# A change to a kernel

A Trainium2 kernel in Tile for eight cores. Each change is traced through the code before it is run; then its result is given, and at the end why.

## The inputs

From the reference program:

~~~python
D_MODEL = 1024
BATCH = 1
SEQ = 1024
DEPTH = 2
N_MIXERS = 2
N_GLA = (DEPTH + 1) // 2
N_DIFF = DEPTH // 2
GLA_HEADS = 4
GLA_DK = D_MODEL // 2
GLA_DV = D_MODEL
GLA_HK = GLA_DK // GLA_HEADS
GLA_HV = GLA_DV // GLA_HEADS
GLA_GATE_RANK = 16
GLA_TAU = 16.0
GLA_CHUNK = 64
DIFF_HEADS = 8
DIFF_HEAD_DIM = D_MODEL // (2 * DIFF_HEADS)
Q_BLOCK = 128
D_FF = -(-8 * D_MODEL // (3 * 256)) * 256
NORM_EPS = 1e-6
SUBLN_EPS = 1e-5
kernel_name = "hybrid_gla_diffattn_swiglu"
_drawn_inputs = setup_float32
def setup_float32(seed: int = 0) -> dict:
    key = jax.random.key(0)
    ks = jax.random.split(key, 20)
    D = D_MODEL
    def w(k, shape, fan_in):
        return jax.random.normal(k, shape, jnp.float32) * fan_in ** -0.5
    def gain(k, shape):
        return 1.0 + 0.02 * jax.random.normal(k, shape, jnp.float32)
    gla_in_w = 2 * GLA_DK + 2 * GLA_DV
    return {
        "x": jax.random.normal(ks[0], (BATCH, SEQ, D), jnp.float32),
        "gla_w_in": w(ks[1], (N_GLA, D, gla_in_w), D),
        "gla_w_gate_a": w(ks[2], (N_GLA, D, GLA_GATE_RANK), D),
        "gla_w_gate_b": w(ks[3], (N_GLA, GLA_GATE_RANK, GLA_DK), GLA_GATE_RANK),
        "gla_b_gate": 0.1 * jax.random.normal(ks[4], (N_GLA, GLA_DK), jnp.float32),
        "gla_norm": gain(ks[5], (N_GLA, GLA_HV)),
        "gla_w_out": w(ks[6], (N_GLA, GLA_DV, D), GLA_DV),
        "diff_w_in": w(ks[7], (N_DIFF, D, 3 * D), D),
        "diff_lam_q1": 0.1 * jax.random.normal(ks[8], (N_DIFF, DIFF_HEAD_DIM), jnp.float32),
        "diff_lam_k1": 0.1 * jax.random.normal(ks[9], (N_DIFF, DIFF_HEAD_DIM), jnp.float32),
        "diff_lam_q2": 0.1 * jax.random.normal(ks[10], (N_DIFF, DIFF_HEAD_DIM), jnp.float32),
        "diff_lam_k2": 0.1 * jax.random.normal(ks[11], (N_DIFF, DIFF_HEAD_DIM), jnp.float32),
        "diff_norm": gain(ks[12], (N_DIFF, 2 * DIFF_HEAD_DIM)),
        "diff_w_out": w(ks[13], (N_DIFF, D, D), D),
        "norm_mixer": gain(ks[14], (DEPTH, D)),
        "norm_ffn": gain(ks[15], (DEPTH, D)),
        "ffn_w_in": w(ks[16], (DEPTH, D, 2 * D_FF), D),
        "ffn_w_out": w(ks[17], (DEPTH, D_FF, D), D_FF),
        "norm_final": gain(ks[18], (D,)),
    }
def setup_float32(seed=0):
    import zlib
    import numpy as np
    out = dict(_drawn_inputs(seed))
    spreads = {}
    factors = {'gla_norm': 3.797,
     'diff_lam_k1': 8.0,
     'diff_lam_q2': 8.0,
     'diff_norm': 6.419,
     'norm_ffn': 2.761,
     'norm_final': 2.902}
    for name, (base, spread) in spreads.items():
        noise = np.random.default_rng([zlib.crc32(name.encode()), seed]).standard_normal(out[name].shape)
        drawn = base * np.exp(spread * noise) if base else spread * noise
        out[name] = __import__('jax').numpy.asarray(drawn.astype(out[name].dtype))
    for name, factor in factors.items():
        out[name] = (out[name] * factor).astype(out[name].dtype)
    return out
def setup_inputs():
    return {k: jnp.asarray(v).astype(jnp.bfloat16) for k, v in setup_float32(0).items()}
~~~

## The kernel

This version passes the check below. Parts that the changes do not touch are left out, as marked.

~~~python
import math
import ml_dtypes
import numpy as np
from concourse import bass, mybir
from concourse.libnrt import ArmIdentity
from concourse.masks import make_identity
from concourse.replica_groups import get_dma_mask_from_physical
BF = mybir.dt.bfloat16
F32 = mybir.dt.float32
ACT = mybir.ActivationFunctionType
ALU = mybir.AluOpType
AX = mybir.AxisListType
GROUPS = [list(range(8))]
LAMBDA_INIT = 0.8 - 0.6 * math.exp(-0.3)
F0 = 256
F1 = 96
def input_shard_spec():
    return {"x": (None, ("core_a", "core_b", "hbm"), None)}
def kernel(tc, ins, outs):
    nc = tc.nc
    out = outs[0]
    pid = nc.sync.partition_id()
    from contextlib import ExitStack
    with ExitStack() as ctx:
        cpool = ctx.enter_context(tc.sbuf_pool(name="consts", bufs=1))
        wpool = ctx.enter_context(tc.sbuf_pool(name="weights", bufs=1))
        apool = ctx.enter_context(tc.sbuf_pool(name="acts", bufs=1))
        ptp = ctx.enter_context(tc.psum_pool(name="ptp", bufs=1))
# ... lines 29 to 33 left out
        def psum_layout(**bufs):
            pstack.close()
            for nme, n in bufs.items():
                mm[nme] = pstack.enter_context(tc.psum_pool(name=f"ps_{nme}", bufs=n, reuse_waits="tile"))
        def bank(dt=F32, shape=None):
            return mm["bank"].tile(shape or [128, 512], dt, name="bank", tag="bank")
        psum_layout(bank=7)
        wsrc = cpool.tile([128, 512], BF, name="wsrc")
        nc.vector.memset(wsrc[:], 0.5)
        def warm(n):
            ps = bank()
            for i in range(n):
                nc.tensor.matmul(ps[:], lhsT=wsrc[:, 0:128], rhs=wsrc[:], start=(i == 0), stop=(i == n - 1))
        warm(5)
        eye = np.eye(128, dtype=np.float32)
        tri_ki = np.triu(np.ones((128, 128), np.float32))
        neg_qk = np.where(np.tril(np.ones((128, 128))) > 0, 0.0, -1e30).astype(np.float32)
        cstb_np = np.concatenate([eye, neg_qk, neg_qk.T, tri_ki], axis=1).astype(ml_dtypes.bfloat16)
        cstb_d = nc.inline_tensor(np.ascontiguousarray(cstb_np))
        cst_d = nc.inline_tensor(np.ascontiguousarray(eye))
        halves = np.zeros((8, 128, 2), np.float32)
        halves[4:, :, 0] = 1.0
        halves[:4, :, 1] = 1.0
        flag_d = nc.inline_tensor(halves)
        cstb = cpool.tile([128, 512], BF, name="cstb")
        vrow = cpool.tile([16, 128], BF, name="vrow")
        nc.scalar.dma_start(out=vrow[:], in_=ins["norm_mixer"].rearrange("a (k p) -> (a k) p", p=128))
        cst = cpool.tile([128, 128], F32, name="cst")
        ident_f = cst[:, 0:128]
        eyeb = cpool.tile([128, 128], BF, name="eyeb")
        ident = eyeb[:]
        make_identity(nc, ident)
        negqk = cstb[:, 128:256]
        negkq = cstb[:, 256:384]
        tri = cstb[:, 384:512]
        def sync_load(out, in_, gate=None):
            ld = nc.sync.dma_start(out=out, in_=in_)
            if gate is not None:
                tc.add_manual_dep(
                    ld.ins,
                    gate.ins.name,
                    mybir.DependencyInfo(mybir.DependencyClass.Sync, mybir.DependencyReason.DATA),
                    reason="weights queue behind the exchange",
                )
            return ld
        xraw = cpool.tile([128, 1024], BF, name="xraw")
        nc.sync.dma_start(out=xraw[:, 0:256], in_=ins["x"][0][:, 0:256])
        nc.sync.dma_start(out=xraw[:, 256:1024], in_=ins["x"][0][:, 256:1024])
        NM = 16
        NV = 20
        vrow2 = cpool.tile([NV, 128], BF, name="vrow2")
        half = pid // 4
        head = pid % 4
        gw = ins["gla_w_in"][0].rearrange("(k p) c -> p k c", p=128)
        wga = wpool.tile([128, 8, 16], BF, name="wga")
        nc.scalar.dma_start(out=wga[:], in_=ins["gla_w_gate_a"][0].rearrange("(k p) c -> p k c", p=128))
        wk = wpool.tile([128, 8, 128], BF, name="wk")
        nc.sync.dma_start(out=wk[:], in_=gw[:, :, bass.ds(head * 128 + 512, 128)])
        flag = cpool.tile([128, 2], F32, name="flag")
        nc.sync.dma_start(out=flag[:], in_=flag_d[bass.ds(pid, 1)].rearrange("o p f -> (o p) f"))
        nc.sync.dma_start(out=vrow2[19:20, :], in_=ins["gla_b_gate"][:, bass.ds(head * 128, 128)])
        wb = wpool.tile([16, 128], BF, name="wb")
        nc.sync.dma_start(out=wb[:], in_=ins["gla_w_gate_b"][0][:, bass.ds(head * 128, 128)])
        nc.sync.dma_start(out=vrow2[0:16, :], in_=ins["norm_ffn"].rearrange("a (k p) -> (a k) p", p=128))
        nc.sync.dma_start(out=vrow2[16:17, :], in_=ins["diff_norm"][:, :])
        nc.sync.dma_start(out=vrow2[17:19, :], in_=ins["gla_norm"].rearrange("a (k p) -> (a k) p", p=128))
        wq = wpool.tile([128, 8, 128], BF, name="wq")
        wv = wpool.tile([128, 8, 256], BF, name="wv")
        wr = wpool.tile([128, 8, 256], BF, name="wr")
        wo_gla = wpool.tile([128, 8, 1024], BF, name="wo_gla", tag="womix")
        dw = ins["diff_w_in"][0].rearrange("(k p) c -> p k c", p=128)
        wdq = wpool.tile([128, 8, 128], BF, name="wdq")
        wdk = wpool.tile([128, 8, 128], BF, name="wdk")
        wdv = wpool.tile([128, 8, 128], BF, name="wdv")
        lam_in = cpool.tile([128, 4, 64], BF, name="lam_in")
        gfin = cpool.tile([128, 1024], BF, name="gfin")
        def load_ffn_in(layer, gate):
            w = ins["ffn_w_in"][layer].rearrange("(k p) c -> p k c", p=128)
            w0 = wpool.tile([128, 8, 2, F0], BF, name=f"fin0_{layer}", tag="fin0")
            w1 = wpool.tile([128, 8, 2, F1], BF, name=f"fin1_{layer}", tag="fin1")
            for u in range(2):
                sync_load(w0[:, :, u, :], w[:, :, bass.ds(pid * 352 + u * 2816, F0)], gate)
            for u in range(2):
                sync_load(w1[:, :, u, :], w[:, :, bass.ds(pid * 352 + u * 2816 + F0, F1)], gate)
            return w0, w1
        def load_ffn_out(layer, t, parts, gate):
            w = ins["ffn_w_out"][layer]
            for r in parts:
                if r < 8:
# ... lines 123 to 137 left out
        ones_f = cpool.tile([128, 128], F32, name="ones_f")
        nc.vector.memset(ones_f[:], 1.0)
        mhalf = cpool.tile([128, 8], F32, name="mhalf")
        nc.vector.memset(mhalf[:], -0.5)
        vcol = cpool.tile([128, NM + NV], F32, name="vcol")
        vps = bank(BF, shape=[128, NM])
        dnorm = cpool.tile([128, 1], F32, name="dnorm")
        nbg = cpool.tile([128, 1], F32, name="nbg")
        def more_vectors():
            vps = ptp.tile([128, NV], BF, name="vps2", tag="tp")
            nc.tensor.transpose(vps[:], vrow2[:], ident[0:NV, 0:NV])
            return vps
        def spread_vectors(vps):
            nc.vector.tensor_copy(vcol[:, NM : NM + NV], vps[:])
            nc.vector.tensor_scalar(nbg[:], vcol[:, 35:36], -1.0, None, ALU.mult)
            nc.vector.tensor_scalar(dnorm[:], vcol[:, 32:33], 1.0 - LAMBDA_INIT, None, ALU.mult)
        def rsqrt(out_ap, in_ap, n, eps):
            nc.gpsimd.tensor_scalar(out_ap, in_ap, 1.0 / n, eps, ALU.mult, ALU.add)
            nc.gpsimd.tensor_tensor(out_ap, out_ap, mhalf[:, 0 : out_ap.shape[-1]], ALU.pow)
        class Gather:
            pass
        phys = {a.logical: a.pa for a in (ArmIdentity(k, n=128) for k in range(128))}
        class Peers:
            def __init__(self, arm):
                self.arm = arm
                self.rank = arm.logical % 8
                self.base = arm.logical - self.rank
            def engines(self, src, dst):
                return get_dma_mask_from_physical(phys[self.base + src].phys, phys[self.base + dst].phys)
            def send(self, cc, out_ap, in_ap, sem, dst, local=None):
                cc.remote_dma(
                    out_ap,
                    in_ap,
                    remote_sem=sem,
                    local_sem=local,
                    pid=phys[self.base + dst].pnc,
                    routing_id=self.arm.pa.rid,
                    dma_engine_mask=self.engines(self.rank, dst),
                )
            def inc(self, srcs):
                return sum(self.engines(r, self.rank).bit_count() for r in srcs)
            def sent(self, dsts):
                return sum(self.engines(self.rank, r).bit_count() for r in dsts)
            def others(self):
                return [self.rank ^ i for i in (1, 2, 3, 0)]
            def group(self):
                g = self.rank - self.rank % 4
                return range(g, g + 4)
        def each_core():
            for arm in tc.SwitchCoreId(engines=[mybir.EngineType.Pool], n=128):
                yield Peers(arm)
        def norm_gather(idx, pieces, produce, finish, gcol, with_rows, mid=None, early=None):
            g = Gather()
            starts = [sum(pieces[:i]) for i in range(len(pieces))]
            where = {k0 + j: (i, j) for i, k0 in enumerate(starts) for j in range(pieces[i])}
            np_ = len(pieces)
            ss = apool.tile([128, np_], F32, name=f"ss{idx}", tag="ss")
            junk = apool.tile([128, 512], BF, name=f"sqj{idx}", tag="sqj")
            xt = apool.tile([128, 8 * 8 * 128], BF, name=f"xt{idx}", tag="xt")
# ... lines 197 to 199 left out
            ]
            npay = 129 if with_rows else 1
            pay = apool.tile([128, npay], F32, name=f"pay{idx}", tag="pay")
            pall = apool.tile([128, 8, npay], F32, name=f"pall{idx}", tag="pall")
            g.ks = [list(range(k0, k0 + n)) for k0, n in zip(starts, pieces)]
            g.tok = lambda k, t: dests[where[k][0]][:, t, where[k][1], :]
            g.mov = lambda k, hh: dests[where[k][0]][:, 4 * hh : 4 * hh + 4, where[k][1], :]
            behind = lambda: None
            with tc.collective(
                replica_groups=GROUPS, shared_outs=[xt[:], pall[:]], sems=np_ + 1
            ) as cc:
                produce(0, 0)
                produce(0, 1)
                for h, (k0, n) in enumerate(zip(starts, pieces)):
# ... lines 214 to 217 left out
                    behind = after
                    if early is not None and h + 1 == np_:
                        early(g)
                    tp = ptp.tile([128, n, 128], BF, name=f"tp{idx}_{h}", tag="tp")
                    for kk in range(n):
                        nc.tensor.transpose(tp[:, kk, :], xb[:, kk * 128 : kk * 128 + 128], ident)
                    if h + 1 < np_:
                        produce(h + 1, 1)
                    nc.scalar.activation(junk[:, 0 : n * 128], xb, ACT.Square, accum_out=ss[:, h : h + 1])
                    mine = apool.tile([128, n, 128], BF, name=f"mine{idx}_{h}", tag=f"mine{h}")
                    c = gcol + k0
                    nc.vector.tensor_tensor(
                        mine[:],
                        tp[:],
                        vcol[:, c : c + n].rearrange("p (n o) -> p n o", o=1).broadcast_to([128, n, 128]),
                        ALU.mult,
                    )
                    inc = cc.remote_dma_broadcast_einops(
                        dests[h].rearrange("p r k t -> p r (k t)"),
                        mine[:].rearrange("p k t -> p (k t)"),
                        remote_sem=cc.sems[h],
                        repeat="R p f -> S p R f",
                    )
                    cc.wait_inc(cc.sems[h], inc, acquire=[dests[h]])
                behind()
                g.piece_trigger = cc.last_trigger
                if mid is not None:
                    mid(g)
                tot = apool.tile([128, 1], F32, name=f"tot{idx}", tag="tot")
                nc.vector.reduce_sum(tot[:], ss[:], axis=AX.X)
                rcol = pay[:, npay - 1 : npay]
                rsqrt(rcol, tot[:], 1024, 1e-6)
                if with_rows:
                    diag = apool.tile([128, 128], F32, name=f"diag{idx}", tag="diag")
                    nc.vector.tensor_scalar(diag[:], ident_f, rcol, None, ALU.mult)
                    rp = ptp.tile([128, 128], F32, name=f"rp{idx}", tag="tp")
                    nc.tensor.matmul(rp[:], lhsT=ones_f[:], rhs=diag[:], start=True, stop=True)
                    nc.vector.tensor_copy(pay[:, 0:128], rp[:])
                inc = cc.remote_dma_broadcast_einops(
                    pall[:], pay[:], remote_sem=cc.sems[np_], repeat="R p f -> S p R f"
                )
                cc.wait_inc(cc.sems[np_], inc, acquire=[pall[:]])
            g.trigger = cc.last_trigger
            g.pall = pall
            g.own = rcol
            g.rcol = lambda t: pall[:, t, npay - 1 : npay]
            g.rows = lambda a, b: pall[:, a:b, 0:128]
            return g
        gstack = ExitStack()
        gpool = gstack.enter_context(tc.sbuf_pool(name="gla", bufs=1))
        rmask = gpool.tile([128, 4, 128], BF, name="rmask")
        Ko = gpool.tile([128, 4, 128], BF, name="Ko")
        A = gpool.tile([128, 4, 128], BF, name="A")
        nc.gpsimd.memset(rmask[:], 1.0)
        nc.gpsimd.memset(rmask[:, :, 0:1], 0.0)
        nc.gpsimd.memset(Ko[:, :, 64:128], 0.0)
        nc.gpsimd.memset(A[:, :, 0:64], 0.0)
        spj = gpool.tile([128, 1], F32, name="spj")
        nc.scalar.activation(spj[:], mhalf[:, 0:1], ACT.Square)
        x0 = gpool.tile([128, 4, 4, 256], BF, name="x0")
        tok = lambda k, t: x0[:, k // 2, t, (k % 2) * 128 : (k % 2) * 128 + 128]
        mov = lambda k: x0[:, k // 2, :, (k % 2) * 128 : (k % 2) * 128 + 128]
        pay0 = gpool.tile([128, 1], F32, name="pay0")
        pall0 = gpool.tile([128, 8, 1], F32, name="pall0")
        ss0 = gpool.tile([128, 2], F32, name="ss0")
        tot0 = gpool.tile([128, 1], F32, name="tot0")
        sq0 = gpool.tile([128, 768], BF, name="sq0")
        with tc.collective(replica_groups=GROUPS, shared_outs=[x0[:], pall0[:]], sems=6) as cc:
            mine = []
            for p in range(4):
                tp = bank(BF, shape=[128, 2, 128])
                for kk in range(2):
                    k = 2 * p + kk
                    nc.tensor.transpose(tp[:, kk, :], xraw[:, k * 128 : k * 128 + 128], ident)
                if p == 0:
                    nc.tensor.transpose(vps[:], vrow[:], ident[0:NM, 0:NM])
                    nc.vector.tensor_copy(vcol[:, 0:NM], vps[:])
                m = gpool.tile([128, 2, 128], BF, name=f"mine0_{p}")
                nc.vector.tensor_tensor(
                    m[:],
                    tp[:],
                    vcol[:, 2 * p : 2 * p + 2].rearrange("p (n o) -> p n o", o=1).broadcast_to([128, 2, 128]),
                    ALU.mult,
                )
                mine.append(m)
            warm(8)
            nc.scalar.activation(sq0[:, 0:256], xraw[:, 0:256], ACT.Square, accum_out=ss0[:, 0:1])
            nc.scalar.activation(sq0[:], xraw[:, 256:1024], ACT.Square, accum_out=ss0[:, 1:2])
            nc.scalar.activation(spj[:], mhalf[:, 0:1], ACT.Softplus)
            nc.vector.reduce_sum(tot0[:], ss0[:], axis=AX.X)
            for peer in each_core():
                for p in range(4):
                    for dst in peer.others():
                        peer.send(
                            cc, x0[:, p, peer.rank % 4, :], mine[p][:].rearrange("p k t -> p (k t)"), cc.sems[p], dst, cc.sems[5]
                        )
                for p in range(4):
                    cc.wait_inc(cc.sems[p], peer.inc(peer.group()), acquire=[x0[:, p]])
                cc.wait_inc(cc.sems[5], 4 * peer.sent(peer.group()), acquire_for_writing=[m[:] for m in mine])
            nc.gpsimd.tensor_scalar(pay0[:], tot0[:], 1.0 / 1024, 1e-6, ALU.mult, ALU.add)
            paid = nc.gpsimd.tensor_tensor(pay0[:], pay0[:], mhalf[:, 0:1], ALU.pow)
            inc = cc.remote_dma_broadcast_einops(
                pall0[:], pay0[:], remote_sem=cc.sems[4], repeat="R p f -> S p R f"
            )
            cc.wait_inc(cc.sems[4], inc, acquire=[pall0[:]])
            begun = cc.last_trigger
        sync_load(wv[:], gw[:, :, bass.ds(head * 256 + 1024, 256)], paid)
        sync_load(wq[:], gw[:, :, bass.ds(head * 128, 128)], begun)
        sync_load(wr[:], gw[:, :, bass.ds(head * 256 + 2048, 256)], begun)
        sync_load(cstb[:, 128:512], cstb_d[:, 128:512], begun)
        sync_load(cst[:], cst_d[:, :], begun)
        for j in range(2):
            sync_load(
                wo_gla[:, 4 * j : 4 * j + 4, :],
                ins["gla_w_out"][0][j * 512 : j * 512 + 512, :].rearrange("(k p) c -> p k c", p=128),
                begun,
            )
        fout = wpool.tile([128, 22, 1024], BF, name="fout_0", tag="fout")
        def fview(t):
            return t[:].rearrange("p c l -> p (c l)")
        S16 = 1.0 / 16.0
        BIG = 1e36
        Sin = gpool.tile([128, 256], BF, name="Sin")
        scc = ctx.enter_context(ExitStack())
        oTm = apool.tile([128, 4, 256], BF, name="oTm", tag="oT")
        ssr = apool.tile([128, 4], F32, name="ssr")
        cc = scc.enter_context(tc.collective(replica_groups=GROUPS, shared_outs=[Sin[:], oTm[:], ssr[:]], sems=4))
        zp = bank(shape=[128, 4, 16])
        kp = bank(shape=[128, 4, 128])
        def project(ps, w, ks_):
            for k in ks_:
                nc.tensor.matmul(ps[:], lhsT=w[:, k, :], rhs=mov(k), start=(k == 0), stop=(k == 7))
        for p in range(4):
            for k in (2 * p, 2 * p + 1):
                for t in range(4):
                    nc.tensor.matmul(
                        zp[:, t, :], lhsT=tok(k, t), rhs=wga[:, k, :], start=(k == 0 and t == 0), stop=(k == 7 and t == 3)
                    )
            if p < 3:
                project(kp, wk, range(2 * p, 2 * p + 2))
            if p == 2:
                vv = more_vectors()
                warm(2)
        rl = gpool.tile([128, 4, 1], F32, name="rl")
        rhi = gpool.tile([128, 4, 1], F32, name="rhi")
        nc.vector.tensor_scalar(rhi[:], pall0[:, 4:8], flag[:, 0:1], None, ALU.mult)
        nc.vector.scalar_tensor_tensor(rl[:], pall0[:, 0:4], flag[:, 1:2], rhi[:], ALU.mult, ALU.add)
        zb = gpool.tile([128, 4, 16], BF, name="zb")
        nc.vector.tensor_tensor(zb[:], zp[:], rl[:].broadcast_to([128, 4, 16]), ALU.mult)
        spread_vectors(vv)
        r2 = gpool.tile([128, 4], F32, name="r2")
        nc.gpsimd.tensor_tensor(r2[:], rl[:, :, 0], rl[:, :, 0], ALU.mult)
        epsr = apool.tile([128, 1], F32, name="epsr")
        nc.gpsimd.tensor_tensor(epsr[:], pay0[:], pay0[:], ALU.mult)
        project(kp, wk, range(6, 8))
        zps = ptp.tile([16, 4, 128], BF, name="zps", tag="tp")
        for t in range(4):
            nc.tensor.transpose(zps[:, t, :], zb[:, t, :], ident)
        zT = gpool.tile([16, 4, 128], BF, name="zT")
        nc.vector.tensor_copy(zT[:], zps[:])
        vz = gpool.tile([128, 4, 256], BF, name="vz")
        vps = [bank(shape=[128, 2, 256]) for _ in range(2)]
        def value(t, ks_=range(8)):
            for k in ks_:
                nc.tensor.matmul(vps[t // 2][:, t % 2, :], lhsT=tok(k, t), rhs=wv[:, k, :], start=(k == 0), stop=(k == 7))
        warm(2)
        value(0, range(4))
        up = bank()
        nc.tensor.matmul(up[:], lhsT=wb[:], rhs=fview(zT), start=True, stop=True)
        value(0, range(4, 8))
        value(1)
        value(2)
        value(3)
        u = gpool.tile([128, 4, 128], F32, name="u")
        nc.scalar.activation(fview(u), up[:], ACT.Softplus, scale=-1.0, bias=nbg[:])
        nc.scalar.activation(spj[:], mhalf[:, 0:1], ACT.Exp)
        C = gpool.tile([128, 4, 128], F32, name="C")
        C4 = C[:].rearrange("p c (b l) -> p c b l", b=2)
        Do = gpool.tile([128, 4, 64], F32, name="Do")
        D = gpool.tile([128, 4, 2, 64], F32, name="D")
        bC = gpool.tile([128, 4, 1], F32, name="bC")
        for h in range(2):
            cs = slice(2 * h, 2 * h + 2)
            flat = slice(256 * h, 256 * h + 256)
            nc.vector.tensor_tensor_scan(fview(C)[:, flat], fview(rmask)[:, flat], fview(u)[:, flat], 0.0, ALU.mult, ALU.add)
            nc.vector.tensor_scalar(bC[:, cs], C[:, cs, 127:128], -S16, None, ALU.mult)
        nc.gpsimd.tensor_tensor(D[:], C4, C4[:, :, :, 31:32].broadcast_to([128, 4, 2, 64]), ALU.subtract)
        nc.gpsimd.tensor_tensor(Do[:], C4[:, :, 0, :], C4[:, :, 1, 31:32].broadcast_to([128, 4, 64]), ALU.subtract)
        bf = lambda nme, shape: gpool.tile(shape, BF, name=nme)
        Eq, Ed, Ekd, Ek = (bf(n, [128, 4, 128]) for n in ("Eq", "Ed", "Ekd", "Ek"))
        Qe, Qp, Qd, Kd, Ke, KeT = (bf(n, [128, 4, 128]) for n in ("Qe", "Qp", "Qd", "Kd", "Ke", "KeT"))
        Eo = bf("Eo", [128, 4, 64])
        dec = gpool.tile([128, 4, 1], F32, name="dec")
        Dh = D[:].rearrange("p c b l -> p (c b l)")
        P = gpool.tile([128, 4], F32, name="P")
        for t in range(2):
            nc.vector.tensor_scalar(vz[:, t, :], vps[0][:, t, :], r2[:, t : t + 1], None, ALU.mult)
        for c in range(4):
            nc.scalar.activation(Ek[:, c, :], C[:, c, :], ACT.Exp, scale=S16, bias=bC[:, c, :])
        for h in range(2):
            cs = slice(2 * h, 2 * h + 2)
            nc.vector.tensor_tensor(Ke[:, cs], Ek[:, cs], kp[:, cs], ALU.mult)
        nc.scalar.activation(dec[:], bC[:], ACT.Exp)
        nc.scalar.activation(fview(Ekd), Dh, ACT.Exp, scale=S16)
        for t in range(2, 4):
            nc.scalar.activation(vz[:, t, :], vps[1][:, t - 2, :], ACT.Copy, scale=r2[:, t : t + 1])
        ktp = ptp.tile([128, 4, 128], BF, name="ktp", tag="tp")
        for c in range(4):
            nc.tensor.transpose(ktp[:, c, :], Ke[:, c, :], ident)
        nc.vector.tensor_copy(KeT[:], ktp[:])
        nc.vector.scalar_tensor_tensor(Kd[:], Ekd[:], BIG, kp[:], ALU.min, ALU.mult)
        qp = bank(shape=[128, 4, 128])
        project(qp, wq, range(2))
        nc.gpsimd.tensor_copy(P[:, 0:1], flag[:, 0:1])
        for c in range(1, 4):
            nc.gpsimd.tensor_tensor(P[:, c : c + 1], P[:, c - 1 : c], dec[:, c - 1, :], ALU.mult)
        S = gpool.tile([128, 2, 256], F32, name="S")
        Sb = bf("Sb", [128, 3, 256])
        Sout = bf("Sout", [128, 256])
        kv = [bank(shape=[128, 2, 256]) for _ in range(2)]
        for c in range(4):
            nc.tensor.matmul(kv[c // 2][:, c % 2, :], lhsT=KeT[:, c, :], rhs=vz[:, c, :], start=True, stop=True)
        nc.scalar.activation(S[:, 0, :], kv[0][:, 0, :], ACT.Copy)
        nc.vector.scalar_tensor_tensor(S[:, 0, :], S[:, 0, :], dec[:, 1, :], kv[0][:, 1, :], ALU.mult, ALU.add)
        nc.vector.scalar_tensor_tensor(S[:, 1, :], S[:, 0, :], dec[:, 2, :], kv[1][:, 0, :], ALU.mult, ALU.add)
        gone = nc.vector.scalar_tensor_tensor(Sout[:], S[:, 1, :], dec[:, 3, :], kv[1][:, 1, :], ALU.mult, ALU.add)
        for peer in each_core():
            peer.send(cc, Sin[:], Sout[:], cc.sems[0], peer.rank ^ 4)
            cc.wait_inc(cc.sems[0], peer.inc([peer.rank ^ 4]), acquire=[Sin[:]])
        fin = load_ffn_in(0, gone)
        project(qp, wq, range(2, 8))
        nc.scalar.activation(Eo[:], Do[:], ACT.Exp, scale=S16)
        nc.scalar.activation(fview(Ed), Dh, ACT.Exp, scale=-S16)
        nc.scalar.activation(Eq[:], C[:], ACT.Exp, scale=-S16)
        nc.vector.tensor_tensor(Ko[:, :, 0:64], Eo[:], kp[:, :, 0:64], ALU.mult)
        nc.vector.scalar_tensor_tensor(Qd[:], Ed[:], BIG, qp[:], ALU.min, ALU.mult)
        nc.vector.tensor_tensor(Qe[:], Eq[:], qp[:], ALU.mult)
        nc.scalar.activation(spj[:], mhalf[:, 0:1], ACT.Silu)
        nc.scalar.activation(Sb[:, 0, :], kv[0][:, 0, :], ACT.Copy)
        for c in range(2):
            nc.scalar.activation(Sb[:, c + 1, :], S[:, c, :], ACT.Copy)
        sr = bf("sr", [128, 4, 256])
        rps = {}
        def gate(c):
            rps[c] = rps[0] if c == 1 else bank(shape=[128, 2, 256])
            for k in range(8):
                nc.tensor.matmul(rps[c][:, c % 2, :], lhsT=tok(k, c), rhs=wr[:, k, :], start=(k == 0), stop=(k == 7))
        def gate_out(c):
            nc.scalar.activation(sr[:, c, :], rps[c][:, c % 2, :], ACT.Silu, scale=rl[:, c, :])
        gate(0)
        pd = bank(shape=[128, 4, 128])
        for c in range(4):
            nc.tensor.matmul(pd[:, c, :], lhsT=Kd[:, c, :], rhs=Qd[:, c, :], start=True, stop=True)
        px = bank(shape=[128, 4, 64])
        for c in range(4):
            nc.tensor.matmul(px[:, c, :], lhsT=Ko[:, c, :], rhs=Qd[:, c, 64:128], start=True, stop=True)
        for b in range(2):
            sl = slice(64 * b, 64 * b + 64)
            nc.vector.tensor_tensor(
                A[sl, :, sl],
                pd[sl, :, sl],
                tri[sl, sl].rearrange("p (o l) -> p o l", o=1).broadcast_to([64, 4, 64]),
                ALU.mult,
            )
        nc.vector.tensor_copy(A[0:64, :, 64:128], px[0:64, :, :])
        for c in range(4):
            nc.scalar.activation(Qp[:, c, :], Qe[:, c, :], ACT.Copy, scale=P[:, c : c + 1])
        nc.vector.reciprocal(epsr[:], epsr[:])
        nc.vector.tensor_scalar(epsr[:], epsr[:], 128e-6, None, ALU.mult)
        gate(1)
        gate_out(0)
        gate_out(1)
        po = [bank(shape=[128, 2, 256]) for _ in range(2)]
        for c in range(4):
            ps = po[c // 2][:, c % 2, :]
# ... lines 493 to 497 left out
        ssg = gpool.tile([128, 4], F32, name="ssg")
# ... lines 499 to 504 left out
        for c in range(4):
            nc.scalar.activation(sq[:], po[c // 2][:, c % 2, :], ACT.Square, accum_out=ssg[:, c : c + 1])
        nc.vector.tensor_tensor(og[:, 0:2, :], po[0][:], sr[:, 0:2, :], ALU.mult)
        for c in range(2, 4):
            gate_out(c)
            oged = nc.vector.tensor_tensor(og[:, c, :], po[1][:, c - 2, :], sr[:, c, :], ALU.mult)
        warm(11)
        for peer in each_core():
            hd = peer.rank % 4
# ... lines 514 to 517 left out
            inc = peer.inc(peer.group())
            cc.wait_inc(cc.sems[2], inc, acquire=[ssr[:]])
            cc.wait_inc(cc.sems[1], inc, acquire=[oTm[:]])
            cc.wait_inc(cc.sems[3], 2 * peer.sent(peer.group()), acquire_for_writing=[og[:], ssg[:]])
        scc.close()
        gstack.close()
        load_ffn_out(0, fout, range(3), oged)
        rh = apool.tile([128, 4], F32, name="rh")
# ... lines 526 to 530 left out
        for h in range(2):
            dg = apool.tile([128, 2, 128], BF, name=f"dg{h}", tag="dg", bufs=2)
# ... lines 533 to 536 left out
        for h in range(2):
# ... lines 538 to 543 left out
            oT.append([apool.tile([128, 2, 128], BF, name=f"oTg{h}{j}") for j in range(2)])
            nc.vector.tensor_scalar(oT[h][0][:], ps[:, 0], vcol[:, 33:34], None, ALU.mult)
            nc.scalar.activation(oT[h][1][:], ps[:, 1], ACT.Copy, scale=vcol[:, 34:35])
        x = cpool.tile([128, 1024], F32, name="xres")
        xb = apool.tile([128, 1024], BF, name="xb")
        class Out:
            def __init__(self, prev, pieces):
                self.prev = prev
                self.pieces = pieces
                ends = [128 * sum(pieces[: i + 1]) for i in range(len(pieces))]
                self.sl = [slice(e - 128 * n, e) for e, n in zip(ends, pieces)]
                self.acc = {}
            def bank(self, p):
                if p not in self.acc:
                    self.acc[p] = bank(shape=[128, 128 * self.pieces[p]])
                return self.acc[p]
            def finish(self, p, want_b=True):
                sl = self.sl[p]
                def after():
                    nc.vector.tensor_tensor(x[:, sl], self.acc[p][:], self.prev[:, sl], ALU.add)
                if want_b:
                    nc.vector.tensor_tensor(xb[:, sl], self.acc[p][:], self.prev[:, sl], ALU.add)
                return xb[:, sl], after
        class GlaOut(Out):
            def produce(self, p, part):
                for r in range(4 * part, 4 * part + 4):
                    nc.tensor.matmul(
                        self.bank(p)[:],
                        lhsT=oT[r // 4][r % 2][:, r // 2 % 2, :],
                        rhs=wo_gla[:, r, self.sl[p]],
                        start=(r == 0),
                        stop=(r == 7),
                    )
        class FfnStart:
            def __init__(self, w0):
                self.w0 = w0
            def __call__(self, g):
                self.pss = {t: bank(shape=[128, 2, F0]) for t in range(5)}
                for t in range(5):
                    for k in g.ks[0]:
                        nc.tensor.matmul(
                            self.pss[t][:], lhsT=g.tok(k, t), rhs=self.w0[:, k], start=(k == 0), stop=(k == 7)
                        )
        def ffn(layer, hg, fin, begun, fout, extra, pieces, loads):
            w0, w1 = fin
            hid = [
                apool.tile([128, 8, F0], BF, name=f"hid0_{layer}", tag="hid0"),
                apool.tile([128, 8, F1], BF, name=f"hid1_{layer}", tag="hid1"),
            ]
            rec = [
                apool.tile([128, 8, F0], BF, name=f"rec0_{layer}", tag="rec0"),
                apool.tile([128, 8, F1], BF, name=f"rec1_{layer}", tag="rec1"),
# ... lines 596 to 598 left out
            def turn(gi):
# ... lines 600 to 602 left out
                dst = apool.tile([128, n, 128], BF, name=f"hT{layer}_{gi}", tag=f"hT{gi}")
# ... lines 604 to 612 left out
            for g, (w, F) in enumerate(((w0, F0), (w1, F1))):
                for ts in (range(5), range(5, 8)):
# ... lines 615 to 624 left out
                    for t in ts:
                        sg = apool.tile([128, F], BF, name=f"sg{layer}_{g}_{t}", tag=f"sg{g}", bufs=3)
# ... lines 627 to 635 left out
                with tc.collective(replica_groups=GROUPS, shared_outs=[rec[g][:]], sems=1) as cc:
                    inc = cc.remote_dma_broadcast_einops(
                        rec[g][:], hid[g][:], remote_sem=cc.sems[0], rearrange="R p S f -> S p R f"
                    )
                    cc.wait_inc(cc.sems[0], inc, acquire=[rec[g][:]])
                loads(g, cc.last_trigger)
            class FfnOut(Out):
                def mms(self, p, ts):
                    for t in ts:
                        nc.tensor.matmul(
                            self.bank(p)[:],
                            lhsT=hT[t],
                            rhs=fout[:, t, self.sl[p]],
                            start=(t == 0),
                            stop=(t == 21),
                        )
                def produce(self, p, part):
                    if p == 0 and part == 0:
                        self.mms(0, range(16))
                        self.mms(1, range(16))
                        turn(2)
                        turn(3)
                    lo = 16 if p < 2 else 0
                    if p > 0:
                        self.mms(p, range(lo, lo + 4) if part == 0 else range(lo + 4, 22))
                    elif part == 0:
                        self.mms(p, range(lo, 22))
# ... lines 663 to 668 left out
        qa = [dpool.tile([128, 1024], BF, name=f"qa{a}") for a in range(2)]
        ka = [dpool.tile([128, 1024], BF, name=f"ka{a}") for a in range(2)]
        MROW = (64, 0)
        vx = dpool.tile([128, 8, 129], BF, name="vx")
        mxp = [dpool.tile([128, 8, 128], BF, name=f"mxp{a}") for a in range(2)]
        def clear():
            for a in range(2):
                lo = slice(64, 128) if a == 0 else slice(0, 64)
                nc.gpsimd.memset(qa[a][lo, :], 0.0)
                nc.gpsimd.memset(ka[a][lo, :], 0.0)
                nc.gpsimd.memset(ka[a][MROW[a] : MROW[a] + 1, :], -1.0)
                nc.gpsimd.memset(mxp[a][:], 0.0)
            nc.gpsimd.memset(vx[:, :, 128:129], 1.0)
        load_ffn_out(0, fout, range(3, 8), h1.trigger)
        def diff_loads(g, trigger):
            if g == 0:
                load_ffn_out(0, fout, range(8, 14), trigger)
                return
            sync_load(wdk[:], dw[:, :, bass.ds(pid * 128 + 1024, 128)], trigger)
            sync_load(wdq[:], dw[:, :, bass.ds(pid * 128, 128)], trigger)
            sync_load(wdv[:], dw[:, :, bass.ds(pid * 128 + 2048, 128)], trigger)
            for i, nme in enumerate(["diff_lam_q1", "diff_lam_k1", "diff_lam_q2", "diff_lam_k2"]):
                sync_load(lam_in[:, i, :], ins[nme][:, :].broadcast_to([128, 64]), trigger)
# ... lines 692 to 695 left out
        def qk_part(h, piece):
            for w, bs, hh in ((wdk, kb, 0), (wdq, qb, 0), (wdk, kb, 1), (wdq, qb, 1)):
                for k in h.ks[piece]:
                    nc.tensor.matmul(bs[hh][:], lhsT=w[:, k, :], rhs=h.mov(k, hh), start=(k == 0), stop=(k == 7))
        def attn_mid(h):
            for piece in range(2):
                qk_part(h, piece)
# ... lines 703 to 705 left out
        wo_diff = wpool.tile([128, 8, 1024], BF, name="wo_diff", tag="womix")
# ... lines 707 to 713 left out
        fout = wpool.tile([128, 22, 1024], BF, name="fout_1", tag="fout")
        load_ffn_out(1, fout, range(14), h2.trigger)
        sync_load(gfin[:], ins["norm_final"].rearrange("(o d) -> o d", o=1).broadcast_to([128, 1024]), h2.trigger)
        lprod = cpool.tile([128, 2, 64], F32, name="lprod")
        nc.vector.tensor_tensor(lprod[:], lam_in[:, 0::2, :], lam_in[:, 1::2, :], ALU.mult)
        lsum = cpool.tile([128, 2], F32, name="lsum")
        nc.vector.reduce_sum(lsum[:], lprod[:], axis=AX.X)
        lexp = cpool.tile([128, 2], F32, name="lexp")
        nc.scalar.activation(lexp[:], lsum[:], ACT.Exp)
        neglam = cpool.tile([128, 1], F32, name="neglam")
# ... lines 724 to 726 left out
        def evac(hh):
            for dst, bs in ((ka, kb), (qa, qb)):
                for a in range(2):
                    pr = slice(64 * a, 64 * a + 64)
                    nc.vector.tensor_tensor(
                        tok4(dst[a][pr, hh * 512 : hh * 512 + 512]),
                        tok4(bs[hh][pr, :]),
                        h2.pall[pr, 4 * hh : 4 * hh + 4, 0:128],
                        ALU.mult,
                    )
        def best(i, a):
            ps = mm["wide"].tile([128, 8, 128], F32, name="wide", tag="wide")
# ... lines 739 to 751 left out
        def rows(i):
            ps = ptp.tile([128, 2, 128], F32, name="mrow", tag="tp")
            for a in range(2):
                nc.tensor.matmul(ps[:, a, :], lhsT=mxp[a][:, i, :], rhs=ident, start=True, stop=True)
            for a in range(2):
                mr = MROW[a]
                nc.scalar.activation(qa[a][mr : mr + 1, i * 128 : i * 128 + 128], ps[mr : mr + 1, a, :], ACT.Copy)
        PT = [dpool.tile([128, 36 * 128], BF, name=f"PT{a}") for a in range(2)]
# ... lines 760 to 778 left out
        od = dpool.tile([128, 8, 128], F32, name="od")
        ORDER = [1, 3, 5, 7, 6, 4, 2, 0]
        GRP = ((0, 4), (4, 6), (6, 8))
        ssd = [dpool.tile([128, b - a], F32, name=f"ssd{a}") for a, b in GRP]
        rsd = dpool.tile([128, 8, 2], F32, name="rsd")
        odT = dpool.tile([128, 8, 128], BF, name="odT")
        pos = {}
        def ssq(n):
            g = 0 if n < 4 else n // 2 - 1
            return ssd[g][:, n - GRP[g][0] : n - GRP[g][0] + 1]
        def values(n):
# ... lines 790 to 797 left out
            if n < 5:
                pos[n] = dpool.tile([128, 2, 129], F32, name=f"pos{n}", tag="pos", bufs=3)
# ... lines 800 to 802 left out
        def recip(n):
            nc.vector.reciprocal(rsd[:, n, :], pos[n][:, :, 128])
        def weigh(n):
            o1 = dpool.tile([128, 128], F32, name=f"o1_{n}", tag="o1", bufs=3)
            eng = nc.gpsimd if n < 5 else nc.vector
            eng.tensor_scalar(o1[:], pos[n][:, 1, 0:128], rsd[:, n, 1:2], neglam[:], ALU.mult, ALU.mult)
            return o1
        def combine(n, o1):
            nc.vector.scalar_tensor_tensor(
                od[:, n, :], pos[n][:, 0, 0:128], rsd[:, n, 0:1], o1[:], ALU.mult, ALU.add
            )
        def square(n):
            sqd = dpool.tile([128, 128], F32, name=f"sqd{n}", tag="sqd", bufs=2)
            nc.vector.scalar_tensor_tensor(
                sqd[:], od[:, n, :], 1.0, od[:, n, :], ALU.mult, ALU.mult, accum_out=ssq(n)
            )
        def subroot(g):
            rsqrt(ssd[g][:], ssd[g][:], 128, 1e-5)
        def subnorm(g):
            lo, hi = GRP[g]
            idx = sorted(range(lo, hi), key=lambda n: ORDER[n])
            otp = ptp.tile([128, 4, 128], BF, name="otp", tag="tp")
            for m, n in enumerate(idx):
                ob = dpool.tile([128, 128], BF, name=f"ob{n}", tag="ob", bufs=3)
# ... lines 827 to 833 left out
        def project_v(c0):
            ps = bank(shape=[128, 4, 128])
            for j in range(4):
                for k in range(8):
                    nc.tensor.matmul(
                        ps[:, j, :], lhsT=h2.tok(k, c0 + j), rhs=wdv[:, k, :], start=(k == 0), stop=(k == 7)
                    )
            for j in range(4):
                nc.scalar.activation(vx[:, c0 + j, 0:128], ps[:, j, :], ACT.Copy, scale=h2.rcol(c0 + j))
# ... lines 843 to 846 left out
        psum_layout(bank=3, wide=2)
# ... lines 848 to 892 left out
        psum_layout(bank=7)
        warm(8)
        oT2 = apool.tile([128, 8, 128], BF, name="oT2", tag="oT")
        with tc.collective(replica_groups=GROUPS, shared_outs=[oT2[:]], sems=1) as cc:
            inc = cc.remote_dma_broadcast_einops(
                oT2[:], odT[:], remote_sem=cc.sems[0], rearrange="R p S f -> S p R f"
            )
            cc.wait_inc(cc.sems[0], inc, acquire=[oT2[:]])
        dstack.close()
        class DiffOut(Out):
            def produce(self, p, part):
                for r in range(4 * part, 4 * part + 4):
                    nc.tensor.matmul(
                        self.bank(p)[:],
                        lhsT=oT2[:, r, :],
                        rhs=wo_diff[:, r, self.sl[p]],
                        start=(r == 0),
                        stop=(r == 7),
                    )
# ... lines 912 to 915 left out
        fss = apool.tile([128, 4], F32, name="fss")
        fj = apool.tile([128, 512], BF, name="fj", tag="sqj")
        ypool = ctx.enter_context(tc.sbuf_pool(name="y", bufs=1, reuse_waits="tile"))
        xg = ypool.tile([128, 1024], F32, name="xg")
        y = [ypool.tile([128, 256], BF, name=f"y{h}") for h in range(4)]
        yall = [ypool.tile([128, 8, 256], BF, name=f"yall{h}") for h in range(4)]
        with tc.collective(replica_groups=GROUPS, shared_outs=[t[:] for t in yall], sems=4) as cc:
# ... lines 923 to 931 left out
            ftot = apool.tile([128, 1], F32, name="ftot")
# ... lines 933 to 939 left out
            for peer in each_core():
                for h in range(4):
                    peer.send(cc, yall[h][:, peer.rank, :], y[h][:], cc.sems[h], 0)
                if peer.rank == 0:
                    for h in range(4):
                        cc.wait_inc(cc.sems[h], peer.inc(range(8)), acquire=[yall[h][:]])
        ov = out[0].rearrange("(r p) f -> p r f", p=128)
        with tc.If(pid == 0):
# ... lines 948 to 950 left out
~~~

## The check

Each version is built for the chip and then run in the instruction-level simulator with its race detector on. The run must end, and the outputs must be finite and agree with the reference within bounds. A version can fail by a data race, a semaphore race, a deadlock, NaN or inf, wrong values, a read of memory that it has not written, or a refusal by the build. The simulator fills memory that was never written with NaN and refuses most reads of bytes that still belong to an earlier tile. Tile gives a tile its slot at its first write; tiles of one tag take their slots in the order in which the code first writes them, while other ready work may be reordered; a deadlock over slots is found when the kernel is built.

## Change 1, to the kernel above

~~~diff
--- before.py
+++ after.py
@@ -179,7 +179,7 @@
             def sent(self, dsts):
                 return sum(self.engines(self.rank, r).bit_count() for r in dsts)
             def others(self):
-                return [self.rank ^ i for i in (1, 2, 3, 0)]
+                return [self.rank ^ i for i in (1, 2, 3)]
             def group(self):
                 g = self.rank - self.rank % 4
                 return range(g, g + 4)
@@ -312,8 +312,8 @@
                             cc, x0[:, p, peer.rank % 4, :], mine[p][:].rearrange("p k t -> p (k t)"), cc.sems[p], dst, cc.sems[5]
                         )
                 for p in range(4):
-                    cc.wait_inc(cc.sems[p], peer.inc(peer.group()), acquire=[x0[:, p]])
-                cc.wait_inc(cc.sems[5], 4 * peer.sent(peer.group()), acquire_for_writing=[m[:] for m in mine])
+                    cc.wait_inc(cc.sems[p], peer.inc(peer.others()), acquire=[x0[:, p]])
+                cc.wait_inc(cc.sems[5], 4 * peer.sent(peer.others()), acquire_for_writing=[m[:] for m in mine])
             nc.gpsimd.tensor_scalar(pay0[:], tot0[:], 1.0 / 1024, 1e-6, ALU.mult, ALU.add)
             paid = nc.gpsimd.tensor_tensor(pay0[:], pay0[:], mhalf[:, 0:1], ALU.pow)
             inc = cc.remote_dma_broadcast_einops(
~~~

### Trace

1. The diff, in order.
   - Hunk 1: `others()` drops the trailing 0, so it yields `rank ^ 1`, `rank ^ 2`, `rank ^ 3`. It feeds the sends of `mine[p]` into `x0`.
   - Hunk 2, first line: the waits on `cc.sems[0..3]` count `peer.inc(peer.others())` in place of `peer.group()`.
   - Hunk 2, second line: the wait on `cc.sems[5]` counts `4 * peer.sent(peer.others())`.
   - No pool, tag, shape or PSUM bank changes.

2. Do the new counts match the increments?
   - For rank 0, `others()` gives 1, 2, 3. For rank 2 it gives 3, 0, 1. For rank 7 it gives 6, 5, 4.
   - XOR with 1 to 3 is symmetric and stays in the group of four, so the senders to a core are exactly its `others()`.
   - For rank 2, `sems[p]` receives engine-count increments from ranks 3, 0 and 1. The wait is the sum of `engines(r, 2).bit_count()` over the same three.
   - `sems[5]` gets four pieces to each of three destinations, against `4 * sent(others)`.
   - The count is exact at p = 0, p = 1 and p = 3, so these waits are met, with no surplus.

3. Is the local read of `mine[p]` still protected? All remaining sends post the local semaphore, and the wait carries `acquire_for_writing=[m[:] for m in mine]` with the full count. No outgoing send is left uncounted, so this place closes.

4. Which parts of `x0` are written?
   - `x0` has shape `[128, 4, 4, 256]`: piece, token block within the group, two k-slices.
   - The only printed write is `peer.send(cc, x0[:, p, peer.rank % 4, :], ...)`, which lands in the destination's `x0` at the sender's index.
   - Rank 0 receives from ranks 1, 2, 3, so blocks 1, 2, 3 of each piece are filled. Block 0 was formerly filled by the send to `rank ^ 0`, now gone.
   - Rank 2 misses block 2. Rank 7 misses block 3. For p = 0, p = 2 and p = 3 the same block is missing each time.

5. Does another instruction fill the missing block?
   - `mine[p]` is a separate tile, `mine0_{p}`, written by the VectorE multiply. No printed line copies it into `x0`.
   - The `remote_dma_broadcast_einops` in the same collective writes `pall0` only, from `pay0`.
   - No memset names `x0`; the four gpsimd memsets cover `rmask`, `Ko` and `A`.
   - `acquire=[x0[:, p]]` names all four blocks, but it is part of a wait and moves no bytes.
   - The block stays unwritten on every core, 4 pieces of 256 bf16, or 2 KiB per partition.

6. Is the missing block read?
   - `tok(k, t)` is `x0[:, k // 2, t, ...]`, and the loop after the collective runs `for t in range(4)` with `lhsT=tok(k, t), rhs=wga[:, k, :]`.
   - On rank 0 at p = 0, k = 0, t = 0, the very first `zp` matmul takes block 0 as stationary operand. On rank 2 it is the third matmul. On rank 7 it is the fourth.
   - `project(kp, wk, ...)` uses `mov(k)`, which spans all four blocks. `value(t)` and `gate(c)` read it as well.
   - No condition skips the own block. The read is therefore certain, after a wait that is satisfied.

7. What do those bytes hold? `x0` comes from `gpool`, opened after consts, weights and acts, and no earlier SBUF pool in the printed code was closed before it. No earlier tile's data is indicated there; the bytes are memory never written, which the simulator holds as NaN. Were the value carried on, `zp` of that token block would be NaN, then `zb`, `zT`, `u` and the state.

8. Do other users of `others()` suffer?
   - The second exchange waits on `peer.inc(peer.group())` for `cc.sems[1]` and `cc.sems[2]`, and on `2 * peer.sent(peer.group())` for `cc.sems[3]`, but its send lines are left out. If they iterate `others()`, those waits would fall short and hang; this cannot be decided.
   - That exchange comes after `og` and `ssg`, which depend on the projections of step 6, so it is met later.
   - The state send uses `peer.rank ^ 4` and the final send uses destination 0; neither is touched.

9. Weighing. The semaphore arithmetic of the first exchange is consistent, so no hang is expected there. The self-send was the only writer of the own block, and the `zp` matmuls read that block on every core and every schedule. That read of unwritten SBUF comes first, ahead of any NaN in an output and of the undecidable second exchange. The forecast is a refused read of unwritten memory, with NaN on the way as the nearest alternative report.

Verdict before the run: it reads memory that it has not written, or goes out of bounds (chance of passing: 2 in 100).

### Result

The version read memory that it had not written, or went out of bounds.

~~~text
concourse.bass_interp.WorkerFailure: Worker process crashed during simulation: 3 (exit code 1), 6 (exit code 1)
Worker 3 raised RuntimeError: Attempt to read data for sbuf tensor x0_178 (id: 35) accessed memory that's uninitialized
(The other workers' errors are in this exception's `raised`, and on stderr.)
~~~

## Trying a fix

Steps 4 to 6 found this. The message's `x0_178` is `x0`; worker 3 is core 2 and lacks block 2, and worker 6 also exited with code 1. Each core needs a local write of its own block. `others()` is restored because left-out sends likely use it, as step 8 feared.

~~~diff
--- before.py
+++ after.py
@@ -180,4 +180,6 @@
                 return sum(self.engines(self.rank, r).bit_count() for r in dsts)
             def others(self):
+                return [self.rank ^ i for i in (1, 2, 3, 0)]
+            def remote(self):
                 return [self.rank ^ i for i in (1, 2, 3)]
             def group(self):
@@ -308,11 +310,12 @@
             for peer in each_core():
                 for p in range(4):
-                    for dst in peer.others():
+                    for dst in peer.remote():
                         peer.send(
                             cc, x0[:, p, peer.rank % 4, :], mine[p][:].rearrange("p k t -> p (k t)"), cc.sems[p], dst, cc.sems[5]
                         )
                 for p in range(4):
-                    cc.wait_inc(cc.sems[p], peer.inc(peer.others()), acquire=[x0[:, p]])
-                cc.wait_inc(cc.sems[5], 4 * peer.sent(peer.others()), acquire_for_writing=[m[:] for m in mine])
+                    cc.wait_inc(cc.sems[p], peer.inc(peer.remote()), acquire=[x0[:, p]])
+                    nc.gpsimd.tensor_copy(x0[:, p, peer.rank % 4, :], mine[p][:].rearrange("p k t -> p (k t)"))
+                cc.wait_inc(cc.sems[5], 4 * peer.sent(peer.remote()), acquire_for_writing=[m[:] for m in mine])
             nc.gpsimd.tensor_scalar(pay0[:], tot0[:], 1.0 / 1024, 1e-6, ALU.mult, ALU.add)
             paid = nc.gpsimd.tensor_tensor(pay0[:], pay0[:], mhalf[:, 0:1], ALU.pow)
~~~

Three remote blocks and one local copy fill each piece, and both counts cover only `remote()`. The copy follows its `wait_inc`, so Pool waits for that piece; all twelve sends precede it on every core, so no cycle appears. Restoring `others()` keeps the `group()` counts of the second exchange valid. No space is added. The main risk is that a compute instruction inside the core switch, writing a shared output, is refused or tracked wrongly. Chance of passing: 77 in 100.

The patched version passed the check.

The run confirms that three remote blocks plus the local `tensor_copy` fill `x0` under the counts of `remote()`; it was not run on a chip. The patch cures the fault, and no printed place needs the same repair. Each copy waits for its piece's remote count although it writes another block, because `acquire=[x0[:, p]]` covers its destination; the `wait_inc` itself does not hold Pool. Restoring `others()` guessed at left-out sends and is not proven necessary.

## Why change 1 failed

The rule comes from the check: a matmul's read of SBUF that nothing has written is refused. A met count gives no cover, since a `wait_inc` makes later accesses of its acquired buffer wait and writes nothing itself. In the passing kernel the trailing 0 in `(1, 2, 3, 0)` sent each core's own block to itself. A chip would be harmed, though this was not run there: the matmuls would use whatever SBUF held.

The trace in hindsight. The forecast was right. Steps 4 and 6 hold and, with the finding of step 5 that nothing else fills the block, decided it. Step 5 counts only the four gpsimd memsets before the exchange and passes over those in `clear()`, none of which names `x0`.

The message settles step 7 in favour of never-written memory over an earlier tile's data. It prints the error of worker 3 alone; that every core has the same fault follows from the code.

The doubt in step 8 about the second exchange rests on left-out send lines. The failing run does not settle it, and neither does the patched version, which gives `others()` its trailing 0 back.

To carry over. When a self-send is dropped from a group exchange and its wait counts are lowered to match, check which other write fills the core's own slot of the receive buffer before the first read that touches that slot.
